# A change to a kernel

A Trainium2 kernel in Tile. Each change is traced through the code before it is run; then its result is given, and at the end why.

## The inputs

From the reference program:

~~~python
D_MODEL = 2048
BATCH = 1
SEQ = 256
DEPTH = 1
ATT_WIDTH = D_MODEL // 2
ATT_HEAD_DIM = 64
ATT_HEADS = ATT_WIDTH // ATT_HEAD_DIM
ATT_KV_HEADS = 4
ATT_KV_WIDTH = ATT_KV_HEADS * ATT_HEAD_DIM
WINDOW = 128
ATT_BLOCK = 128
ML_WIDTH = D_MODEL // 2
ML_HEADS = 4
ML_HEAD_DIM = ML_WIDTH // ML_HEADS
ML_CHUNK = 64
CONV_WIDTH = 4
F_BIAS_LO = 3.0
F_BIAS_HI = 6.0
N_BRANCHES = 2
PEER_HEADS = 8
N_KEYS = 128
N_EXPERTS = N_KEYS * N_KEYS
PEER_KEY_DIM = 128
PEER_TOPK_HALF = 16
PEER_TOPK = 16
PEER_TOKEN_BLOCK = 128
EPS = 1e-6
NEG_INF = -1e30
IN_SIZES = (ATT_WIDTH, ATT_KV_WIDTH, ATT_KV_WIDTH,
            ML_WIDTH, ML_WIDTH, ML_WIDTH, ML_WIDTH, ML_HEADS, ML_HEADS,
            N_BRANCHES * D_MODEL)
IN_WIDTH = sum(IN_SIZES)
F_OFFSET = ATT_WIDTH + 2 * ATT_KV_WIDTH + 4 * ML_WIDTH + ML_HEADS
kernel_name = "hybrid_swa_mlstm_peer_block"
_drawn_inputs = setup_inputs
def setup_inputs(seed: int = 0) -> dict:
    key = jax.random.key(seed)
    ks = jax.random.split(key, 20)
    f32 = jnp.float32
    def nrm(k, shape, scale):
        return jax.random.normal(k, shape, f32) * scale
    Dp = DEPTH
    b_in = nrm(ks[3], (Dp, IN_WIDTH), 0.02)
    b_in = b_in.at[:, F_OFFSET:F_OFFSET + ML_HEADS].add(jnp.linspace(F_BIAS_LO, F_BIAS_HI, ML_HEADS))
    return {
        "x": nrm(ks[0], (BATCH, SEQ, D_MODEL), 1.0),
        "norm_mix_g": 1.0 + nrm(ks[1], (Dp, D_MODEL), 0.02),
        "w_in": nrm(ks[2], (Dp, D_MODEL, IN_WIDTH), D_MODEL ** -0.5),
        "b_in": b_in,
        "conv_w": nrm(ks[4], (Dp, CONV_WIDTH, 2 * ML_WIDTH), CONV_WIDTH ** -0.5),
        "conv_b": nrm(ks[5], (Dp, 2 * ML_WIDTH), 0.02),
        "q_norm_g": 1.0 + nrm(ks[6], (Dp, ATT_HEAD_DIM), 0.02),
        "k_norm_g": 1.0 + nrm(ks[7], (Dp, ATT_HEAD_DIM), 0.02),
        "sinks": nrm(ks[8], (Dp, ATT_HEADS), 0.5),
        "ml_norm_g": 1.0 + nrm(ks[9], (Dp, ML_WIDTH), 0.02),
        "w_proj_att": nrm(ks[10], (Dp, ATT_WIDTH, D_MODEL), ATT_WIDTH ** -0.5),
        "w_proj_ml": nrm(ks[11], (Dp, ML_WIDTH, D_MODEL), ML_WIDTH ** -0.5),
        "w_out": nrm(ks[12], (Dp, D_MODEL, D_MODEL), D_MODEL ** -0.5),
        "norm_ffn_g": 1.0 + nrm(ks[13], (Dp, D_MODEL), 0.02),
        "w_peer_q": nrm(ks[14], (Dp, D_MODEL, PEER_HEADS * 2 * PEER_KEY_DIM), D_MODEL ** -0.5),
        "peer_keys": nrm(ks[15], (Dp, PEER_HEADS, 2, N_KEYS, PEER_KEY_DIM), PEER_KEY_DIM ** -0.5),
        "peer_u": nrm(ks[16], (Dp, N_EXPERTS, D_MODEL), D_MODEL ** -0.5),
        "peer_v": nrm(ks[17], (Dp, N_EXPERTS, D_MODEL), PEER_HEADS ** -0.5),
    }
def setup_inputs(seed=0):
    import zlib
    import numpy as np
    out = dict(_drawn_inputs(seed))
    spreads = {}
    factors = {'norm_mix_g': 2.693,
     'conv_b': 36.402,
     'q_norm_g': 6.733,
     'k_norm_g': 6.597,
     'sinks': 143.628,
     'ml_norm_g': 15.082,
     'norm_ffn_g': 13.741}
    for name, (base, spread) in spreads.items():
        noise = np.random.default_rng([zlib.crc32(name.encode()), seed]).standard_normal(out[name].shape)
        drawn = base * np.exp(spread * noise) if base else spread * noise
        out[name] = __import__('jax').numpy.asarray(drawn.astype(out[name].dtype))
    for name, factor in factors.items():
        out[name] = (out[name] * factor).astype(out[name].dtype)
    return out
~~~

## The kernel

This version passes the check below. Parts that the changes do not touch are left out, as marked.

~~~python
from contextlib import ExitStack
import concourse.bass as bass
import concourse.tile as tile
from concourse import mybir
from concourse._compat import with_exitstack
from concourse.masks import make_identity
F32 = mybir.dt.float32
F32R = mybir.dt.float32r
U32 = mybir.dt.uint32
I32 = mybir.dt.int32
AF = mybir.ActivationFunctionType
OP = mybir.AluOpType
AX = mybir.AxisListType
PSUM = bass.MemoryType.PSUM
DRAM = bass.MemoryType.DRAM
P = 128
T = 256
NT = T // P
D = 2048
KT = D // P
AH, AKV, DH = 16, 4, 64
MH, MD = 4, 256
PH, NK, TOPK = 8, 128, 16
NE = NK
EPS = 1e-6
NEG = -1e30
LOW = -3.0e38
HU = 1024
QU = 512
SP = 32
ND = T - SP
PARTS = P // SP
HD = D // PARTS
ROW = 0.75
@with_exitstack
def hybrid_block_kernel(ctx: ExitStack, tc: tile.TileContext, a, out):
    nc = tc.nc
    V, S, G, PE = nc.vector, nc.scalar, nc.gpsimd, nc.tensor
    cst = ctx.enter_context(tc.tile_pool(name="cst", bufs=1))
    strm = ctx.enter_context(tc.tile_pool(name="strm", bufs=4))
    xx = ctx.enter_context(tc.tile_pool(name="xx", bufs=1))
    dram = ctx.enter_context(tc.tile_pool(name="dram", bufs=1, space=DRAM))
    pmm = ctx.enter_context(tc.tile_pool(name="pmm", bufs=4, space=PSUM))
    psd = ctx.enter_context(tc.tile_pool(name="psd", bufs=4, space=PSUM))
    def pool(stack, name, bufs=1):
        return stack.enter_context(tc.tile_pool(name=name, bufs=bufs, reuse_waits="tile"))
    S.preload_act_table_set("natural_log_exp_and_others")
    ident = cst.tile([P, P], F32, name="ident")
    make_identity(nc, ident)
    ones = cst.tile([P, P], F32, name="ones")
    V.memset(ones, 1.0)
    rb = cst.tile([P, T], F32, name="rb")
    rcol = cst.tile([P, NT], F32, name="rcol")
    gcol = cst.tile([P, 2 * KT], F32, name="gcol")
    nc.sync.dma_start(gcol, a["gcol"])
    def rows(src, n):
        return bass.AP(tensor=src.tensor, offset=src.offset, ap=[[0, P], [1, n]])
    def rsqrt_(dst, src, tmp, n):
        V.tensor_scalar(src, src, 1.0 / n, EPS, op0=OP.mult, op1=OP.add)
        S.activation(dst, src, AF.Ln)
        S.activation(dst, dst, AF.Exp, scale=-0.5)
        V.tensor_mul(tmp, dst, dst)
        V.tensor_mul(tmp, tmp, src)
        V.tensor_scalar(tmp, tmp, -0.5, 1.5, op0=OP.mult, op1=OP.add)
        V.tensor_mul(dst, dst, tmp)
    def sigm(dst, src, nbias=0.0):
        S.activation(dst, src, AF.Exp, scale=-1.0, bias=nbias)
        V.tensor_scalar(dst, dst, 1.0, 1e38, op0=OP.add, op1=OP.min)
        sh = list(dst.shape)
        r = wk.tile(sh, F32, name=f"sr{sh[1]}", bufs=2)
        S.activation(r, dst, AF.Ln)
        S.activation(r, r, AF.Exp, scale=-1.0)
        V.tensor_mul(dst, dst, r)
        V.scalar_tensor_tensor(dst, dst, 2.0, r, op0=OP.subtract, op1=OP.mult, reverse0=True)
    def split(hi, lo, src):
        S.activation(hi, src, AF.Copy)
        V.tensor_sub(lo, src, hi.bitcast(F32))
    def load(src):
        raw = strm.tile([P, HU], F32, name="raw")
        nc.sync.dma_start(raw, src)
        return raw
    def parts_of(raw):
        hi = strm.tile([P, HU], F32R, name="hi", bufs=2)
        lo = strm.tile([P, HU], F32R, name="lo", bufs=2)
        split(hi, lo, raw)
        return hi, lo
    side, later, rows_todo = [], [], []
    pace = [0.0, 0.0]
    row_rate = [0.0]
    def cost(x):
        return x[0] if isinstance(x, tuple) else 1.0
    def tick():
        x = side.pop(0)
        f = x[1] if isinstance(x, tuple) else x
        if callable(f):
            f()
        elif next(f, f) is None:
            side.insert(min(1, len(side)), x)
    def flush():
        while later:
            later.pop(0)()
    def drain():
        flush()
        while side:
            tick()
    def step(parts, consume, rate):
# ... lines 107 to 111 left out
        pace[0] = min(pace[0] + rate, 4.0)
# ... lines 113 to 118 left out
        while side and pace[0] >= cost(side[0]):
            pace[0] -= cost(side[0])
            tick()
    def run(units, rate=1.0):
        ready = None
        for u in units:
            nxt = (parts_of(load(u[0])), u[1])
            if ready:
                step(*ready, rate)
            ready = nxt
        if ready:
            step(*ready, rate)
    def ws_units(src, X, evac, kts=KT):
        st = {}
        per = HU // P
        def consume(h):
            def f(parts):
                if h == 0:
                    st["ps"] = pmm.tile([P, QU], F32, name="mm")
                ps = st["ps"]
                hi, lo = parts
                for j in range(per):
                    k = h * per + j
                    w = slice(j * P, (j + 1) * P)
                    PE.matmul(ps, hi[:, w], X[:, k].rearrange("p s t -> p (s t)"), start=(k == 0), stop=False)
                for j in range(per):
                    k = h * per + j
                    w = slice(j * P, (j + 1) * P)
                    PE.matmul(ps[:, :T], lo[:, w], X[:, k, 0], start=False, stop=(k == kts - 1))
                if h == kts // per - 1:
                    evac(ps)
            return f
        return [(src[:, h * HU:(h + 1) * HU], consume(h)) for h in range(kts // per)]
    def wm_units(src, X, evac, pre):
# ... lines 153 to 155 left out
        def consume(h):
            def f(parts):
                if h == 0:
                    st["ps"] = [pmm.tile([P, QU], F32, name="mm") for _ in range(NT)]
                    pre()
                hi, lo = [[part[:, q * QU:(q + 1) * QU] for q in range(per)] for part in parts]
                todo = [(q, t) for q in range(per) for t in range(NT)]
                for q, t in todo:
                    k = h * per + q
                    ts = slice(t * P, (t + 1) * P)
                    PE.matmul(st["ps"][t], xh[:, k, ts], hi[q], start=(k == 0), stop=False)
                    PE.matmul(st["ps"][t], xl[:, k, ts], hi[q], start=False, stop=False)
                for q, t in todo:
                    k = h * per + q
                    ts = slice(t * P, (t + 1) * P)
                    PE.matmul(st["ps"][t], xh[:, k, ts], lo[q], start=False, stop=(k == KT - 1))
                if h == KT // per - 1:
                    for t in range(NT):
                        evac(t, st["ps"][t])
            return f
        return [(src[:, h * HU:(h + 1) * HU], consume(h)) for h in range(KT // per)]
    def total(dst, a_, b_):
        S.activation(dst, b_, AF.Copy)
        V.tensor_add(dst, a_, dst)
    def finish_norm(acc):
        ps = psd.tile([P, QU], F32, name="sd")
        PE.matmul(ps[:, :T], ones, acc, start=True, stop=True)
        nv = wk.tile([P, T], F32, name="nv", tag="b1", bufs=NB["b1"])
        nsc = wk.tile([P, T], F32, name="nsc", tag="b1", bufs=NB["b1"])
        S.activation(nv, ps[:, :T], AF.Copy)
        rsqrt_(rb, nv, nsc, D)
        pc = psd.tile([P, QU], F32, name="sd")
        for t in range(NT):
            PE.transpose(pc[:, t * P:(t + 1) * P], rb[:, t * P:(t + 1) * P], ident)
        V.tensor_copy(rcol, pc[:, 0:T:P])
    x1d = dram.tile([T, D], F32, name="x1d")
    xgd = dram.tile([P, KT, ND], F32, name="xgd")
    exd = dram.tile([SP, PH * TOPK], F32, name="exd")
    X = xx.tile([P, KT, 2, T], F32R, name="X")
    mixer = ExitStack()
    mg = pool(mixer, "mg", 1)
    acol = mg.tile([P, 2 * KT * 6 + 2 * KT], F32, name="acol")
# ... lines 198 to 203 left out
    at = mg.tile([P, KT // 2, 2, T], F32R, name="at")
    mlx = mg.tile([P, KT // 2, 2, T], F32R, name="mlx")
    sqa = mg.tile([P, T], F32, name="sqa")
    wk = pool(mixer, "wk", 2)
    NB = {"b4": 4, "b2": 3, "b1": 6}
    mixs = ExitStack()
    mix = pool(mixs, "mix", 1)
    nbg = mg.tile([P, 2 * KT], F32, name="nbg")
    def load_x(c):
        xt = wk.tile([P, 4, T], F32, name="xt", tag="b4", bufs=NB["b4"])
        nc.sync.dma_start(xt, a["xT"][:, c * 4:(c + 1) * 4])
        return xt
    def norm_x(c):
        xt = xts[c]
        for j in range(4):
            k = c * 4 + j
            sq = wk.tile([P, T], F32, name="sq", tag="b1", bufs=NB["b1"])
# ... lines 221 to 228 left out
            xg = wk.tile([P, T], F32, name="xg", tag="b1", bufs=NB["b1"])
            V.tensor_scalar(xg, xt[:, j], gcol[:, k:k + 1], None, op0=OP.mult)
            split(X[:, k, 0], X[:, k, 1], xg)
    bgt = mix.tile([2 * MH, 1], F32, name="bgt")
    diff = mix.tile([P, P], F32, name="diff")
    tri = mix.tile([P, P], F32, name="tri")
    mskT = mix.tile([P, P], F32, name="mskT")
    msk = mix.tile([P, 2, P], F32, name="msk")
    sel = mix.tile([MH, MH, P], F32, name="sel")
    snk = mix.tile([P, AH], F32, name="snk")
    def mixer_consts():
        nc.sync.dma_start(bgt, a["bgt"])
        G.iota(diff, pattern=[[1, P]], base=0, channel_multiplier=-1, allow_small_or_imprecise_dtypes=True)
        V.tensor_scalar(tri, diff, 0.0, None, op0=OP.is_ge)
        V.tensor_scalar(mskT, diff, 0.0, NEG, op0=OP.is_lt, op1=OP.mult)
        V.tensor_scalar(msk[:, 0], diff, 0.0, NEG, op0=OP.is_le, op1=OP.mult)
        V.tensor_scalar(msk[:, 1], diff, 0.0, NEG, op0=OP.is_gt, op1=OP.mult)
        V.tensor_copy(sel, ident[:MH, :MH].unsqueeze(2).to_broadcast([MH, MH, P]))
        nc.sync.dma_start(snk, rows(a["sinks"], AH))
    gt = mix.tile([P, NT, 2 * MH], F32, name="gt")
    cc = mix.tile([P, 3, MH], F32, name="cc")
    em = mix.tile([P, NT, MH], F32, name="em")
    mr = [mix.tile([MH, 3, P], F32, name=f"mr{i}") for i in range(2)]
    mrow = mr[1]
    def evac_if(ps):
        rows_ = mix.tile([2 * MH, T], F32, name="ifr")
# ... lines 255 to 257 left out
        S.activation(rows_, rows_, AF.Identity, bias=bgt)
        def turn_gates():
            gps = psd.tile([P, QU], F32, name="sd")
            for t in range(NT):
                PE.transpose(gps[:, t * 8:t * 8 + 8], rows_[:, t * P:(t + 1) * P], ident[:2 * MH, :2 * MH])
            V.tensor_copy(gt, gps[:, 0:16].rearrange("p (t g) -> p t g", g=8))
            side.append(gate_chain())
        later.append(turn_gates)
    def gate_chain():
        fg = gt[:, :, 4:8]
        ig = gt[:, :, 0:4]
        lf = mix.tile([P, NT, MH], F32, name="lf")
        lft = mix.tile([P, NT, MH], F32, name="lft")
        V.tensor_scalar(lft, fg, -1.0, None, op0=OP.mult)
        V.tensor_max(lft, lft, fg)
        S.activation(lft, lft, AF.Exp, scale=-1.0)
        S.activation(lft, lft, AF.Ln, bias=1.0)
        V.tensor_scalar(lf, fg, 0.0, None, op0=OP.min)
        V.tensor_sub(lf, lf, lft)
        yield
        bps = psd.tile([P, QU], F32, name="sd")
# ... lines 279 to 281 left out
        bt = mix.tile([P, NT, MH], F32, name="bt")
# ... lines 283 to 286 left out
        cps = psd.tile([P, QU], F32, name="sd")
# ... lines 288 to 291 left out
        r0 = mix.tile([MH, 1], F32, name="r0")
# ... lines 293 to 304 left out
        mps = psd.tile([P, QU], F32, name="sd")
# ... lines 306 to 309 left out
        S.activation(em, em, AF.Exp, scale=-1.0)
    zqk = mix.tile([P, KT, T + 3], F32, name="zqk")
    G.memset(zqk[:, :, 0:3], 0.0)
    mqk = zqk[:, :, 3:]
    def conv(n):
        z = zqk[:, n]
        ac = wk.tile([P, T], F32, name="ac", tag="b1", bufs=NB["b1"])
        S.activation(ac, z[:, 0:T], AF.Identity, bias=cb[:, n:n + 1], scale=cw[:, n, 0:1])
        for j in range(1, 4):
            V.scalar_tensor_tensor(ac, z[:, j:j + T], cw[:, n, j:j + 1], ac, op0=OP.mult, op1=OP.add)
        e = wk.tile([P, T], F32, name="e", tag="b1", bufs=NB["b1"])
        sigm(e, ac)
        V.tensor_mul(mqk[:, n], ac, e)
    def evac_conv(n):
        def f(ps):
            total(mqk[:, n], ps[:, :T], ps[:, T:])
            V.tensor_mul(mqk[:, n], mqk[:, n], rb)
            later.append(lambda: S.activation(mqk[:, n], mqk[:, n], AF.Identity, bias=bz[:, n:n + 1]))
            side.append(lambda: conv(n))
        return f
# ... lines 330 to 344 left out
    p2 = parts_of(raws[2])
# ... lines 346 to 352 left out
    units = []
# ... lines 354 to 358 left out
    aqk = mix.tile([P, NT, 1280], F32, name="aqk", tag="aqk")
    av = mix.tile([P, NT, 256], F32, name="av")
    v1 = mix.tile([P, NT, MH, MD + 1], F32, name="v1")
    V.memset(v1[:, :, :, MD:MD + 1], 1.0)
    bt_cur = {}
    def pre_bias(b):
        def f():
            t = wk.tile([P, QU], F32, name="bb")
            nc.sync.dma_start(t, rows(a["bm"][b:b + 1], QU))
            bt_cur[b] = t
        return f
# ... lines 370 to 372 left out
            def stt(dst, sl):
                V.scalar_tensor_tensor(dst, ps[:, sl] if len(dst.shape) == 2 else
                                       ps[:, sl].rearrange("p (h d) -> p h d", d=MD),
                                       rcol[:, t:t + 1],
                                       bb[:, sl] if len(dst.shape) == 2 else
                                       bb[:, sl].rearrange("p (h d) -> p h d", d=MD),
                                       op0=OP.mult, op1=OP.add)
# ... lines 380 to 389 left out
    units = []
# ... lines 391 to 393 left out
    NQ = AH + AKV
    ss = mix.tile([P, NT, NQ], F32, name="ss")
    sst = mix.tile([P, NT, NQ], F32, name="sst")
    rq = mix.tile([P, NT, NQ], F32, name="rq")
    for t in range(NT):
        for g in range(5):
            sqt = wk.tile([P, 4, DH], F32, name="sq", tag="b1", bufs=NB["b1"])
# ... lines 401 to 404 left out
    qkT = mg.tile([P, AH // 2 + AKV, T], F32, name="qkT", tag="gA")
    qT = qkT[:, 0:AH // 2]
    kT = qkT[:, AH // 2:]
    for t in range(NT):
        ts = slice(t * P, (t + 1) * P)
        for g in range(4):
            src = aqk[:, t, g * 256:(g + 1) * 256].rearrange("p (h d) -> p h d", d=DH)
            V.tensor_mul(src, src, rq[:, t, g * 4:(g + 1) * 4].unsqueeze(2).to_broadcast([P, 4, DH]))
            ps = psd.tile([P, QU], F32, name="sd")
# ... lines 414 to 417 left out
        kd = wk.tile([P, AKV, 2, DH], F32, name="kd", tag="b2", bufs=NB["b2"])
# ... lines 419 to 421 left out
        ps = psd.tile([P, QU], F32, name="sd")
# ... lines 423 to 425 left out
    def attend(t, g):
# ... lines 427 to 429 left out
        s2 = wk.tile([P, 4, T], F32, name="s2", tag="b4", bufs=NB["b4"])
        for hp in range(2):
            ps = psd.tile([P, QU], F32, name="sd")
# ... lines 433 to 444 left out
        mx = wk.tile([P, 3, 4], F32, name="mx")
# ... lines 446 to 457 left out
        po = psd.tile([P, QU], F32, name="sd")
        blocks = range(k0 // P, NT)
        for kb in blocks:
            pt = psd.tile([P, QU], F32, name="sd")
# ... lines 462 to 464 left out
            pT = wk.tile([P, 4, P], F32, name="pT", tag="b2", bufs=NB["b2"])
# ... lines 466 to 476 left out
    mo = mix.tile([P, NT, MH * MD], F32, name="mo", tag="aqk")
    units = []
# ... lines 479 to 482 left out
    mlg = mix.tile([P, MH * MD], F32, name="mlg")
# ... lines 484 to 489 left out
    def mlstm_head(h):
        pm = psd.tile([P, QU], F32, name="sd")
        PE.matmul(pm[:, 0:T], sel[:, h], mrow[:, 0:NT].rearrange("h t q -> h (t q)"), start=True, stop=True)
        yield
        dT = wk.tile([P, 3, P], F32, name="dT")
# ... lines 495 to 499 left out
        ps = psd.tile([P, QU], F32, name="sd")
# ... lines 501 to 508 left out
        sc = MD ** -0.5
# ... lines 510 to 512 left out
        hv = wk.tile([P, NT, MD], F32, name="hv", tag="b2", bufs=NB["b2"])
        sm = wk.tile([P, 4, NT], F32, name="sm")
        yield
        for t in range(NT):
            pn = psd.tile([P, QU], F32, name="sd")
# ... lines 518 to 531 left out
            sq = wk.tile([P, T], F32, name="sq", tag="b1", bufs=NB["b1"])
# ... lines 533 to 538 left out
        pt = psd.tile([P, QU], F32, name="sd")
# ... lines 540 to 546 left out
    gA = mg.tile([P, KT, T], F32, name="gA", tag="gA")
    def sig(dst, ps, n):
        total(dst, ps[:, :T], ps[:, T:])
        V.tensor_mul(dst, dst, rb)
        later.append(lambda: sigm(dst, dst, nbg[:, n:n + 1]))
    def evac_gA(n):
        return lambda ps: sig(gA[:, n], ps, n)
    gm = {}
    def evac_gM(n):
        def f(ps):
            gm[n] = wk.tile([P, T], F32, name="gm", tag="b1", bufs=NB["b1"])
            sig(gm[n], ps, KT + n)
        return f
    def evac_pA(n):
        def f(ps):
            s = wk.tile([P, T], F32, name="pa", tag="b1", bufs=NB["b1"])
            total(s, ps[:, :T], ps[:, T:])
            V.tensor_mul(gA[:, n], s, gA[:, n])
        return f
    def evac_pM(n):
        def f(ps):
            s = wk.tile([P, T], F32, name="pm", tag="b1", bufs=NB["b1"])
            total(s, ps[:, :T], ps[:, T:])
            V.tensor_mul(gm[n], s, gm[n])
            V.tensor_add(gm[n], gm[n], gA[:, n])
            split(mx_[:, n, 0], mx_[:, n, 1], gm[n])
        return f
    units = []
    for n in range(KT):
        units += ws_units(a["w_g"][n], X, evac_gA(n))
    for n in range(KT):
        units += ws_units(a["w_pa"][n], at, evac_pA(n), kts=KT // 2)
    run(units, 1.0)
    drain()
    mixs.close()
    late = pool(mixer, "late", 1)
    mx_ = late.tile([P, KT, 2, T], F32R, name="mx_")
    units = []
    for n in range(KT + 1):
# ... lines 586 to 590 left out
        units += ws_units(a["w_pm"][n], mlx, evac_pM(n), kts=KT // 2)
    run(units)
    X2 = xx.tile([P, KT, 2, T], F32R, name="X")
    stage = {}
    def turn_x1(n, x1, so):
        pt = psd.tile([P, QU], F32, name="sd")
        for t in range(NT):
            PE.transpose(pt[:, t * P:(t + 1) * P], x1[:, t * P:(t + 1) * P], ident)
        V.tensor_copy(so[:, :, (n % 4) * P:(n % 4 + 1) * P],
                      pt[:, 0:T].rearrange("p (t d) -> p t d", d=P))
        if n % 4 == 3:
            c0 = (n - 3) * P
            nc.sync.dma_start(x1d[:, c0:c0 + QU].rearrange("(t p) d -> p t d", p=P), so)
    def evac_out(n):
        def f(ps):
            if n % 4 == 0:
                stage["x"] = wk.tile([P, 4, T], F32, name="xt", tag="b4", bufs=NB["b4"])
                nc.sync.dma_start(stage["x"], a["xT"][:, n:n + 4])
                stage["o"] = wk.tile([P, NT, QU], F32, name="xo", tag="b4", bufs=NB["b4"])
# ... lines 610 to 612 left out
            sq = wk.tile([P, T], F32, name="sq", tag="b1", bufs=NB["b1"])
            S.activation(sq, x1, AF.Square)
            if n == 0:
                G.tensor_copy(sqa, sq)
            else:
                G.tensor_add(sqa, sqa, sq)
            xg = wk.tile([P, T], F32, name="xg", tag="b1", bufs=NB["b1"])
            V.tensor_scalar(xg, x1, gcol[:, KT + n:KT + n + 1], None, op0=OP.mult)
            split(X2[:, n, 0], X2[:, n, 1], xg)
            S.dma_start(xgd[:, n], xg[:, SP:])
            later.append(lambda so=stage["o"]: turn_x1(n, x1, so))
        return f
    units = []
    for n in range(KT):
        units += ws_units(a["w_o"][n], mx_, evac_out(n))
    run(units)
    flush()
    finish_norm(sqa)
    mixer.close()
    exc = pool(ctx, "exc", 1)
    NS = PH * TOPK
    iot = ones
    G.iota(iot, pattern=[[1, P]], base=0, channel_multiplier=0, allow_small_or_imprecise_dtypes=True)
    gT = exc.tile([P, T], F32, name="gT")
    ngT = exc.tile([P, T], F32, name="ngT")
    i0T = exc.tile([P, T], F32, name="i0T")
    i1T = exc.tile([P, T], F32, name="i1T")
    part = exc.tile([P, 1], F32, name="part")
    for c in range(PARTS):
        V.memset(part[c * SP:(c + 1) * SP], float(c))
    pair = exc.tile([P, SP], F32, name="pair")
    V.tensor_reduce(pair, ident.rearrange("p (c t) -> p t c", c=PARTS), axis=AX.X, op=OP.add)
    NSL = 6
    slab = [exc.tile([P, HD], F32, name=f"slab{j}") for j in range(NSL)]
    NA = 80
    wA = exc.tile([P, NA, ND], F32, name="wA")
    eb = pool(ctx, "eb", 2)
    def load_xg():
        nc.sync.dma_start(wA[:, 0:KT], xgd)
    def norm_xg(c):
        xs = wA[:, 4 * c:4 * c + 4]
        V.tensor_mul(xs, xs, rb[:, SP:].unsqueeze(1).to_broadcast([P, 4, ND]))
    side += [(0.1, load_xg)] + [(1.0, lambda c=c: norm_xg(c)) for c in range(KT // 4)]
    second = []
    tks = ExitStack()
    tk = pool(tks, "tk", 1)
    keysT = tk.tile([P, 2 * PH, NK], F32, name="keysT", tag="keysT")
    nc.sync.dma_start(keysT, a["keysT"])
    sc = tk.tile([P, NT, 2 * PH, NK], F32, name="sc")
    st_ = tk.tile([P, NT, 2 * PH, TOPK], F32, name="st_")
    it_ = tk.tile([P, NT, 2 * PH, TOPK], U32, name="it_")
    itf = tk.tile([P, NT, 2 * PH, TOPK], F32, name="itf")
    def top16(vals, ov, oi):
        V.max(out=ov[:, 0:8], in_=vals)
        V.max_index(oi[:, 0:8], ov[:, 0:8], vals)
        V.match_replace(vals, ov[:, 0:8], vals, LOW)
        V.max(out=ov[:, 8:16], in_=vals)
        V.max_index(oi[:, 8:16], ov[:, 8:16], vals)
    def score(n, q):
        p2 = psd.tile([P, QU], F32, name="sd")
        for t in range(NT):
            PE.matmul(p2[:, t * NK:(t + 1) * NK], q[:, t * P:(t + 1) * P], keysT[:, n], start=True, stop=True)
        S.activation(sc[:, :, n], p2[:, 0:NT * NK].rearrange("p (t k) -> p t k", k=NK), AF.Copy)
        for t in range(NT):
            (side, second)[t].append((1.7, lambda t=t: top16(sc[:, t, n], st_[:, t, n], it_[:, t, n])))
    def evac_q(n):
        def g(ps):
            q = eb.tile([P, T], F32, name="z")
            total(q, ps[:, :T], ps[:, T:])
            V.tensor_mul(q, q, rb)
            later.append(lambda: score(n, q))
        return lambda ps: later.append(lambda: g(ps))
    W = [wA, None]
    def wv(i):
        return W[0][:, i] if i < NA else W[1][:, i - NA]
    done = {"tok": 0, "e": 0}
    def sum_u(i, ps):
        z = eb.tile([P, ND], F32, name="z")
        total(z, ps[:, :ND], ps[:, ND:2 * ND])
        later.append(lambda: act_u(i, z))
    def act_u(i, z):
        k = done["tok"]
        if k < ND:
            S.activation(wv(i)[:, k:], z[:, k:], AF.Gelu)
        if k > 0:
            S.activation(z[:, :k], z[:, :k], AF.Gelu)
            V.tensor_mul(wv(i)[:, :k], wv(i)[:, :k], z[:, :k])
        done["e"] = i + 1
    own = {}
    def u_units(i0, i1):
        st = {}
        per = HU // P
        def consume(i, h):
            def f(parts):
                Xn = own["Xn"]
                if h == 0:
                    st["ps"] = pmm.tile([P, QU], F32, name="mm")
                ps = st["ps"]
                hi, lo = parts
                for j in range(per):
                    k = h * per + j
                    w = slice(j * P, (j + 1) * P)
                    PE.matmul(ps[:, :2 * ND], hi[:, w], Xn[:, k].rearrange("p s t -> p (s t)"),
                              start=(k == 0), stop=False)
                for j in range(per):
                    k = h * per + j
                    w = slice(j * P, (j + 1) * P)
                    PE.matmul(ps[:, :ND], lo[:, w], Xn[:, k, 0], start=False, stop=(k == KT - 1))
                if h == KT // per - 1:
                    later.append(lambda: sum_u(i, ps))
            return f
        return [(a["u"][i][:, h * HU:(h + 1) * HU], consume(i, h)) for i in range(i0, i1) for h in range(KT // per)]
    E0 = 66
    a16 = tk.tile([P, TOPK], F32, name="a16")
    G.iota(a16, pattern=[[1, TOPK]], base=0, channel_multiplier=0, allow_small_or_imprecise_dtypes=True)
    ts_ = tk.tile([P, PH, TOPK], F32, name="ts_")
    po_ = tk.tile([P, PH, TOPK], U32, name="po_")
    ab = tk.tile([P, 2, PH, TOPK], U32, name="ab")
    abf = tk.tile([P, 2, PH, TOPK], F32, name="abf")
    pf = tk.tile([P, PH, TOPK], F32, name="pf")
    iv = tk.tile([P, 3, NS], F32, name="iv")
    gs = tk.tile([P, 2, PH], F32, name="gs")
    NC = 4 * TOPK + 12 * 4
    def pick16(t, h):
        cd = tk.tile([P, NC], F32, name="cd", bufs=2)
        s0, s1 = st_[:, t, 2 * h], st_[:, t, 2 * h + 1]
        for o, a0, a1, nb in ((0, 0, 4, TOPK), (4 * TOPK, 4, TOPK, 4)):
            n = a1 - a0
            V.tensor_tensor(cd[:, o:o + n * nb].rearrange("p (a b) -> p a b", b=nb),
                            s0[:, a0:a1].unsqueeze(2).to_broadcast([P, n, nb]),
                            s1[:, 0:nb].unsqueeze(1).to_broadcast([P, n, nb]), op=OP.add)
        top16(cd, ts_[:, h], po_[:, h])
    def decode(t):
        V.tensor_copy(itf[:, t], it_[:, t])
        V.tensor_scalar(ab[:, 0], po_, 4, None, op0=OP.logical_shift_right)
        V.tensor_scalar(ab[:, 1], po_, 2, None, op0=OP.logical_shift_right)
        V.tensor_copy(abf, ab)
        V.tensor_copy(pf, po_)
        fa, fb = abf[:, 0], abf[:, 1]
        V.scalar_tensor_tensor(fa, fb, -12.0, fa, op0=OP.add, op1=OP.max)
        V.scalar_tensor_tensor(fb, fa, -16.0, pf, op0=OP.mult, op1=OP.add)
        V.scalar_tensor_tensor(pf, fa, -4.0, pf, op0=OP.mult, op1=OP.add)
        V.scalar_tensor_tensor(fb, pf, -48.0, fb, op0=OP.add, op1=OP.max)
    HG = PH // 2
    def lookup(t, c, g):
        hs = slice(g * HG, (g + 1) * HG)
        sh = [P, HG, TOPK, TOPK]
        oh = own["oh"][:, g]
        V.tensor_tensor(oh, abf[:, c, hs].unsqueeze(3).to_broadcast(sh),
                        a16.unsqueeze(1).unsqueeze(1).to_broadcast(sh), op=OP.is_equal)
        src = itf[:, t].rearrange("p (h c) k -> p c h k", c=2)[:, c, hs]
        G.tensor_mul(oh, oh, src.unsqueeze(2).to_broadcast(sh))
        yield
        V.tensor_reduce(iv[:, c, g * HG * TOPK:(g + 1) * HG * TOPK], oh, axis=AX.X, op=OP.add)
    def gates(t):
        gv = iv[:, 2].rearrange("p (h k) -> p h k", k=TOPK)
        V.tensor_sub(gv, ts_, ts_[:, :, 0:1].to_broadcast([P, PH, TOPK]))
        S.activation(gv, gv, AF.Exp)
        V.tensor_reduce(gs[:, 0], gv, axis=AX.X, op=OP.add)
        V.reciprocal(gs[:, 1], gs[:, 0])
        V.tensor_mul(gv, gv, gs[:, 1].unsqueeze(2).to_broadcast([P, PH, TOPK]))
    def turn(t):
        pi = psd.tile([P, QU], F32, name="sd")
        for c in range(3):
            PE.transpose(pi[:, c * P:(c + 1) * P], iv[:, c], ident)
        V.tensor_copy(i0T[:, t * P:(t + 1) * P], pi[:, 0:P])
        V.tensor_scalar(i1T[:, t * P:(t + 1) * P], pi[:, P:2 * P], -1.0, None, op0=OP.mult)
        V.tensor_copy(gT[:, t * P:(t + 1) * P], pi[:, 2 * P:3 * P])
        V.tensor_scalar(ngT[:, t * P:(t + 1) * P], pi[:, 2 * P:3 * P], -1.0, None, op0=OP.mult)
    keep = tc.keep_in_program_order
    tables = {"u": a["ur"], "v": a["v"].rearrange("e (c d) -> (e c) d", d=HD)}
    def turn_to_grid():
        own["Xn"] = xx.tile([P, KT, 2, ND], F32R, name="X")
        for c in range(KT // 4):
            k = slice(4 * c, 4 * c + 4)
            split(own["Xn"][:, k, 0], own["Xn"][:, k, 1], wA[:, k])
    own["x"] = exc.tile([P, HD], F32, name="ox")
    own["ixf"] = slab[NSL - 2][:, 0:NS]
    own["dots"] = exc.tile([P, NS], F32, name="odots")
    own["ix"] = exc.tile([P, NS], U32, name="oix")
    own["zt"] = exc.tile([P, SP], F32, name="ozt")
    def fetch(table, s):
        ix = own["ix"]
        keep(G.indirect_dma_start(out=slab[s % NSL], out_offset=None, in_=tables[table],
                                  in_offset=bass.IndirectOffsetOnAxis(ap=ix[:, s:s + 1], axis=0)))
    def quarter_rows(dst, src):
        for c in range(PARTS):
            G.dma_start(dst[c * SP:(c + 1) * SP], src[:, c * HD:(c + 1) * HD])
    def own_x():
        quarter_rows(own["x"], x1d[0:SP])
        g = a["grow"]
        quarter_rows(slab[NSL - 1], bass.AP(tensor=g.tensor, offset=g.offset, ap=[[0, SP], [1, D]]))
    def own_index():
        V.tensor_mul(own["x"], own["x"], slab[NSL - 1])
        ef = tk.tile([SP, NS], F32, name="ef")
        V.scalar_tensor_tensor(ef, iv[0:SP, 0], float(NK), iv[0:SP, 1], op0=OP.mult, op1=OP.add)
        G.dma_start(exd, ef)
        for c in range(PARTS):
            G.dma_start(own["ixf"][c * SP:(c + 1) * SP], exd)
    def own_rows():
        V.tensor_scalar(own["ixf"], own["ixf"], float(PARTS), part, op0=OP.mult, op1=OP.add)
        V.tensor_copy(own["ix"], own["ixf"])
        for s in range(NSL):
            fetch("u", s)
        rows_todo.extend([lambda s=s: dot(s) for s in range(NS)])
    def dot(s):
        sl = slab[s % NSL]
        (V.scalar_tensor_tensor(sl, sl, 1.0, own["x"], op0=OP.mult, op1=OP.mult,
                                    accum_out=own["dots"][:, s:s + 1]))
        if s + NSL < NS:
            fetch("u", s + NSL)
    def own_weights():
        zt, wt, wgt = own["zt"], slab[0][:, 0:NS], own["dots"]
        zp = psd.tile([P, QU], F32, name="sd")
        PE.matmul(zp[:, 0:SP], own["dots"], pair, start=True, stop=True)
        yield
        V.tensor_mul(zt, zp[:, 0:SP], rb[:, 0:SP])
        S.activation(zt, zt, AF.Gelu)
        V.tensor_mul(wt.rearrange("p (c t) -> p c t", c=PARTS), zt.unsqueeze(1).to_broadcast([P, PARTS, SP]),
                     gT[:, 0:SP].unsqueeze(1).to_broadcast([P, PARTS, SP]))
        yield
        wp = psd.tile([P, QU], F32, name="sd")
        PE.transpose(wp[:, 0:NS], wt, ident)
        V.tensor_copy(wgt, wp[:, 0:NS])
        for s in range(NSL):
            fetch("v", s)
    def add_row(s):
        w = own["dots"][:, s:s + 1]
        if s == 0:
            (V.tensor_scalar(own["x"], slab[0], w, None, op0=OP.mult))
        else:
            (V.scalar_tensor_tensor(own["x"], slab[s % NSL], w, own["x"], op0=OP.mult, op1=OP.add))
        if s + NSL < NS:
            fetch("v", s + NSL)
    def choose():
        own["oh"] = tk.tile([P, 2, HG, TOPK, TOPK], F32, name="oh", tag="keysT")
        for t in range(NT):
            if t:
                side.extend(second)
            side.extend([(1.9, lambda t=t, h=h: pick16(t, h)) for h in range(PH)])
            side.extend([(2.6, lambda t=t: decode(t)), (0.9, lambda t=t: gates(t))])
            side.extend([(1.2, lookup(t, c, g)) for c in range(2) for g in range(2)])
            side.append((1.3, lambda t=t: turn(t)))
            if t == 0:
                side.extend([(1.0, own_index)] + [(1.0, lambda: None)] * 3 + [(0.5, own_rows)])
        own_x()
    def first(f, u):
        def g(parts):
            f()
            u[1](parts)
        return (u[0], g)
    row_rate[0] = 0.5
    dve_order = tc.manual_schedule(engines={mybir.EngineType.DVE})
    dve_order.__enter__()
    units = []
    for n in range(2 * PH):
        units += ws_units(a["w_pq"][n], X2, evac_q(n))
    ue = u_units(0, E0)
    ue[0] = first(turn_to_grid, ue[0])
    ue[2] = first(choose, ue[2])
    run(units + ue, 1.0)
    drain()
    tks.close()
    wpool = pool(ctx, "wpool", 1)
    W[1] = wpool.tile([P, NE - NA, ND], F32, name="wB")
    TG = 4
    def scatter(t0):
        A = eb.tile([P, TG, NK], F32, name="A")
        B = eb.tile([P, TG, NK], F32, name="B")
        V.tensor_tensor(A, iot.unsqueeze(1).to_broadcast([P, TG, NK]),
                        i0T[:, t0:t0 + TG].unsqueeze(2).to_broadcast([P, TG, NK]), op=OP.is_equal)
        for j in range(TG):
            t = t0 + j
            S.activation(B[:, j], iot, AF.Square, bias=i1T[:, t:t + 1])
            S.activation(B[:, j], B[:, j], AF.Relu, bias=gT[:, t:t + 1], scale=ngT[:, t:t + 1])
        yield
        ps = psd.tile([P, TG, NK], F32, name="sd")
        for j in range(TG):
            PE.matmul(ps[:, j], B[:, j], A[:, j], start=True, stop=True)
        yield
        m = done["e"]
        c0 = t0 - SP
        for s, (lo, hi) in enumerate(((0, NA), (NA, NE))):
            for x0, x1, mul in ((lo, min(max(m, lo), hi), True), (max(min(m, hi), lo), hi, False)):
                if x1 <= x0:
                    continue
                dst = W[s][:, x0 - lo:x1 - lo, c0:c0 + TG]
                src = ps[:, :, x0:x1].rearrange("p t i -> p i t")
                if mul:
                    V.tensor_mul(dst, src, dst)
                else:
                    S.activation(dst, src, AF.Copy)
        done["tok"] = c0 + TG
    side += [(0.7, scatter(t0)) for t0 in range(SP, T, TG)]
    left = 2 * (NE - E0) - 6
    row_rate[0] = len(rows_todo) / left
    run(u_units(E0, NE), (ROW * len(rows_todo) + 2.1 * len(side)) / left)
    drain()
    while rows_todo:
        rows_todo.pop(0)()
    NB2 = HU // P
    NR = 8
    EG = 4
    ring = xx.tile([P, NR, 2, ND], F32R, name="X")
# ... lines 917 to 920 left out
    oT = [eb.tile([P, 2, ND], F32, name="oT", tag="AB"[j % 2]) for j in range(NB2 // 2)]
# ... lines 922 to 924 left out
    def load_x1():
        nc.sync.dma_start(x1[0:n0, 0], x1d[SP:P])
        nc.sync.dma_start(x1[:, 1], x1d[P:T])
        for c in range(PARTS):
            nc.sync.dma_start(x1s[c * SP:(c + 1) * SP], x1d[0:SP, c * HD:(c + 1) * HD])
    acc = {}
    def split_w(i):
        e = slice(i % NR, i % NR + EG)
        src = W[0][:, i:i + EG] if i < NA else W[1][:, i - NA:i - NA + EG]
        split(ring[:, e, 0], ring[:, e, 1], src)
    def v_consume(i, h):
        def f(parts):
            if i == 0:
                acc[h] = [(psd, pmm)[j % 2].tile([P, QU], F32, name=("sd", "mm")[j % 2]) for j in range(NB2)]
            if i % EG == 1:
                split_w((i - 1 + EG) % NE)
            hi, lo = parts
            both = ring[:, i % NR].rearrange("p s t -> p (s t)")
            for j in range(NB2):
                PE.matmul(acc[h][j][:, :2 * ND], hi[:, j * P:(j + 1) * P], both, start=(i == 0), stop=False)
            for j in range(NB2):
                PE.matmul(acc[h][j][:, :ND], lo[:, j * P:(j + 1) * P], ring[:, i % NR, 0],
                          start=False, stop=(i == NE - 1))
            if i == NE - 1:
                for j in range(NB2):
                    total(outT[h][j], acc[h][j][:, :ND], acc[h][j][:, ND:2 * ND])
        return f
    def finish(q):
        for t in range(NT):
            n = n0 if t == 0 else P
            pt = (psd, pmm)[t].tile([P, QU], F32, name=("sd", "mm")[t])
            for b in range(4):
                src = outT[q // 2][q % 2 * 4 + b]
                PE.transpose(pt[0:n, b * P:(b + 1) * P], src[:, 0:n] if t == 0 else src[:, n0:], ident)
            o = x1[0:n, t, q * QU:(q + 1) * QU]
            V.tensor_add(o, pt[0:n], o)
            nc.sync.dma_start(out[SP:P, q * QU:(q + 1) * QU] if t == 0 else out[P:T, q * QU:(q + 1) * QU], o)
    def own_out():
        V.tensor_add(own["x"], own["x"], x1s)
        for c in range(PARTS):
            nc.sync.dma_start(out[0:SP, c * HD:(c + 1) * HD], own["x"][c * SP:(c + 1) * SP])
    units = [(a["v"][i * P:(i + 1) * P, h * HU:(h + 1) * HU], v_consume(i, h)) for h in range(2) for i in range(NE)]
    ow = own_weights()
    next(ow), next(ow), next(ow, None)
    split_w(0)
    rows_todo += [lambda s=s: add_row(s) for s in range(NS)]
    row_rate[0] = NS / (len(units) - 12)
    pace[1] = 0.0
    units[NE + 40] = first(load_x1, units[NE + 40])
    units[-3] = first(own_out, units[-3])
    run(units)
    flush()
    assert not rows_todo
    for q in range(4):
        finish(q)
    dve_order.__exit__(None, None, None)
def kernel(**inputs):
    import numpy as np
    import concourse.bacc as bacc
    from concourse.bass_utils import run_bass_kernel_spmd
    z = {k: np.asarray(v)[0] for k, v in inputs.items()}
    cut = np.cumsum([0, 1024, 256, 256, 1024, 1024, 1024, 1024, 4, 4, 4096])
    w, b = z["w_in"], z["b_in"]
    def cols(m, i, j=None):
        return m[..., cut[i]:cut[i + 1 if j is None else j]]
    def stat(m):
        k, n = m.shape
        return np.ascontiguousarray(
            m.reshape(k // P, P, n // P, P).transpose(2, 1, 0, 3)).reshape(n // P, P, k)
    def col(v):
        return v.reshape(-1, P).T
    wt = np.concatenate([cols(w, 0, 3), cols(w, 5, 7)], axis=1)
    bm = np.concatenate([cols(b, 0, 3), cols(b, 5, 7)])
    cw = z["conv_w"]
    acol = np.concatenate([
        col(cols(b, 3, 5)),
        cw.reshape(4, KT, P).transpose(2, 1, 0).reshape(P, KT * 4),
        col(z["conv_b"]),
        col(cols(b, 9)),
        np.tile(z["q_norm_g"], 2)[:, None], np.tile(z["k_norm_g"], 2)[:, None],
        np.zeros((P, 94), np.float32)], axis=1)
    arrays = {
        "xT": z["x"].T.reshape(KT, P, T).transpose(1, 0, 2),
        "gcol": np.concatenate([col(z["norm_mix_g"]), col(z["norm_ffn_g"])], axis=1),
        "acol": acol,
        "w_if": stat(np.pad(cols(w, 7, 9), ((0, 0), (0, P - 8))))[0],
        "bgt": cols(b, 7, 9)[:, None],
        "sinks": z["sinks"][None],
        "mlg": z["ml_norm_g"][None],
        "w_qk": stat(cols(w, 3, 5)),
        "w_g": stat(cols(w, 9)),
        "w_tok": wt.reshape(KT, P, 7, QU).transpose(2, 1, 0, 3).reshape(7, P, KT * QU),
        "bm": bm.reshape(7, QU),
        "w_pa": stat(z["w_proj_att"]),
        "w_pm": stat(z["w_proj_ml"]),
        "w_o": stat(z["w_out"]),
        "w_pq": stat(z["w_peer_q"]),
        "keysT": z["peer_keys"].reshape(2 * PH, NK, P).transpose(2, 0, 1),
        "u": z["peer_u"].reshape(NE, P, KT, P).transpose(0, 3, 2, 1).reshape(NE, P, D),
        "ur": z["peer_u"].reshape(PARTS * NE * P, HD),
        "grow": z["norm_ffn_g"][None],
        "v": z["peer_v"],
    }
    arrays = {k: np.ascontiguousarray(v) for k, v in arrays.items()}
    nc = bacc.Bacc("TRN2", target_bir_lowering=False, num_devices=1)
    aps = {k: nc.dram_tensor(k, v.shape, mybir.dt.from_np(v.dtype), kind="ExternalInput").ap()
           for k, v in arrays.items()}
    o = nc.dram_tensor("out", (T, D), F32, kind="ExternalOutput").ap()
    with tile.TileContext(nc) as tc:
        hybrid_block_kernel(tc, aps, o)
    r = run_bass_kernel_spmd(nc, [arrays], core_ids=[0])
    return r.results[0]["out"].reshape(1, T, D)
~~~

## The check

Each version is built for the chip and then run in the instruction-level simulator with its race detector on. The run must end, and the outputs must be finite and agree with the reference within bounds. A version can fail by a data race, a semaphore race, a deadlock, NaN or inf, wrong values, a read of memory that it has not written, or a refusal by the build. The simulator fills memory that was never written with NaN and refuses most reads of bytes that still belong to an earlier tile. Tile gives a tile its slot at its first write; tiles of one tag take their slots in the order in which the code first writes them, while other ready work may be reordered; a deadlock over slots is found when the kernel is built.

## Change 1, to the kernel above

~~~diff
--- before.py
+++ after.py
@@ -634,7 +634,6 @@
     iot = ones
     G.iota(iot, pattern=[[1, P]], base=0, channel_multiplier=0, allow_small_or_imprecise_dtypes=True)
     gT = exc.tile([P, T], F32, name="gT")
-    ngT = exc.tile([P, T], F32, name="ngT")
     i0T = exc.tile([P, T], F32, name="i0T")
     i1T = exc.tile([P, T], F32, name="i1T")
     part = exc.tile([P, 1], F32, name="part")
@@ -652,7 +651,7 @@
     def norm_xg(c):
         xs = wA[:, 4 * c:4 * c + 4]
         V.tensor_mul(xs, xs, rb[:, SP:].unsqueeze(1).to_broadcast([P, 4, ND]))
-    side += [(0.1, load_xg)] + [(1.0, lambda c=c: norm_xg(c)) for c in range(KT // 4)]
+    load_xg()
     second = []
     tks = ExitStack()
     tk = pool(tks, "tk", 1)
@@ -672,9 +671,13 @@
         p2 = psd.tile([P, QU], F32, name="sd")
         for t in range(NT):
             PE.matmul(p2[:, t * NK:(t + 1) * NK], q[:, t * P:(t + 1) * P], keysT[:, n], start=True, stop=True)
-        S.activation(sc[:, :, n], p2[:, 0:NT * NK].rearrange("p (t k) -> p t k", k=NK), AF.Copy)
-        for t in range(NT):
-            (side, second)[t].append((1.7, lambda t=t: top16(sc[:, t, n], st_[:, t, n], it_[:, t, n])))
+        def take():
+            S.activation(sc[:, :, n], p2[:, 0:NT * NK].rearrange("p (t k) -> p t k", k=NK), AF.Copy)
+            later.append(rank)
+        def rank():
+            for t in range(NT):
+                (side, second)[t].append((1.7, lambda t=t: top16(sc[:, t, n], st_[:, t, n], it_[:, t, n])))
+        later.append(take)
     def evac_q(n):
         def g(ps):
             q = eb.tile([P, T], F32, name="z")
@@ -722,7 +725,7 @@
                     later.append(lambda: sum_u(i, ps))
             return f
         return [(a["u"][i][:, h * HU:(h + 1) * HU], consume(i, h)) for i in range(i0, i1) for h in range(KT // per)]
-    E0 = 66
+    E0 = 58
     a16 = tk.tile([P, TOPK], F32, name="a16")
     G.iota(a16, pattern=[[1, TOPK]], base=0, channel_multiplier=0, allow_small_or_imprecise_dtypes=True)
     ts_ = tk.tile([P, PH, TOPK], F32, name="ts_")
@@ -772,14 +775,14 @@
         V.reciprocal(gs[:, 1], gs[:, 0])
         V.tensor_mul(gv, gv, gs[:, 1].unsqueeze(2).to_broadcast([P, PH, TOPK]))
     def turn(t):
+        later.append(lambda: turn_pe(t))
+    def turn_pe(t):
         pi = psd.tile([P, QU], F32, name="sd")
         for c in range(3):
             PE.transpose(pi[:, c * P:(c + 1) * P], iv[:, c], ident)
         V.tensor_copy(i0T[:, t * P:(t + 1) * P], pi[:, 0:P])
-        V.tensor_scalar(i1T[:, t * P:(t + 1) * P], pi[:, P:2 * P], -1.0, None, op0=OP.mult)
+        V.tensor_copy(i1T[:, t * P:(t + 1) * P], pi[:, P:2 * P])
         V.tensor_copy(gT[:, t * P:(t + 1) * P], pi[:, 2 * P:3 * P])
-        V.tensor_scalar(ngT[:, t * P:(t + 1) * P], pi[:, 2 * P:3 * P], -1.0, None, op0=OP.mult)
-    keep = tc.keep_in_program_order
     tables = {"u": a["ur"], "v": a["v"].rearrange("e (c d) -> (e c) d", d=HD)}
     def turn_to_grid():
         own["Xn"] = xx.tile([P, KT, 2, ND], F32R, name="X")
@@ -793,8 +796,8 @@
     own["zt"] = exc.tile([P, SP], F32, name="ozt")
     def fetch(table, s):
         ix = own["ix"]
-        keep(G.indirect_dma_start(out=slab[s % NSL], out_offset=None, in_=tables[table],
-                                  in_offset=bass.IndirectOffsetOnAxis(ap=ix[:, s:s + 1], axis=0)))
+        G.indirect_dma_start(out=slab[s % NSL], out_offset=None, in_=tables[table],
+                             in_offset=bass.IndirectOffsetOnAxis(ap=ix[:, s:s + 1], axis=0))
     def quarter_rows(dst, src):
         for c in range(PARTS):
             G.dma_start(dst[c * SP:(c + 1) * SP], src[:, c * HD:(c + 1) * HD])
@@ -854,7 +857,7 @@
             side.extend([(1.2, lookup(t, c, g)) for c in range(2) for g in range(2)])
             side.append((1.3, lambda t=t: turn(t)))
             if t == 0:
-                side.extend([(1.0, own_index)] + [(1.0, lambda: None)] * 3 + [(0.5, own_rows)])
+                side.extend([(1.0, own_index)] + [(1.0, lambda: None)] * 4 + [(0.5, own_rows)])
         own_x()
     def first(f, u):
         def g(parts):
@@ -862,15 +865,17 @@
             u[1](parts)
         return (u[0], g)
     row_rate[0] = 0.5
-    dve_order = tc.manual_schedule(engines={mybir.EngineType.DVE})
-    dve_order.__enter__()
+    in_order = tc.manual_schedule()
+    in_order.__enter__()
     units = []
     for n in range(2 * PH):
         units += ws_units(a["w_pq"][n], X2, evac_q(n))
     ue = u_units(0, E0)
     ue[0] = first(turn_to_grid, ue[0])
-    ue[2] = first(choose, ue[2])
-    run(units + ue, 1.0)
+    ue[4] = first(choose, ue[4])
+    for c in range(KT // 4):
+        units[20 + 2 * c] = first(lambda c=c: norm_xg(c), units[20 + 2 * c])
+    run(units + ue, 1.1)
     drain()
     tks.close()
     wpool = pool(ctx, "wpool", 1)
@@ -883,8 +888,7 @@
                         i0T[:, t0:t0 + TG].unsqueeze(2).to_broadcast([P, TG, NK]), op=OP.is_equal)
         for j in range(TG):
             t = t0 + j
-            S.activation(B[:, j], iot, AF.Square, bias=i1T[:, t:t + 1])
-            S.activation(B[:, j], B[:, j], AF.Relu, bias=gT[:, t:t + 1], scale=ngT[:, t:t + 1])
+            G.tensor_scalar(B[:, j], iot, i1T[:, t:t + 1], gT[:, t:t + 1], op0=OP.is_equal, op1=OP.mult)
         yield
         ps = psd.tile([P, TG, NK], F32, name="sd")
         for j in range(TG):
@@ -906,10 +910,8 @@
     side += [(0.7, scatter(t0)) for t0 in range(SP, T, TG)]
     left = 2 * (NE - E0) - 6
     row_rate[0] = len(rows_todo) / left
-    run(u_units(E0, NE), (ROW * len(rows_todo) + 2.1 * len(side)) / left)
-    drain()
-    while rows_todo:
-        rows_todo.pop(0)()
+    rate2 = (ROW * len(rows_todo) + 2.1 * len(side)) / left
+    units2 = u_units(E0, NE)
     NB2 = HU // P
     NR = 8
     EG = 4
@@ -964,20 +966,30 @@
         for c in range(PARTS):
             nc.sync.dma_start(out[0:SP, c * HD:(c + 1) * HD], own["x"][c * SP:(c + 1) * SP])
     units = [(a["v"][i * P:(i + 1) * P, h * HU:(h + 1) * HU], v_consume(i, h)) for h in range(2) for i in range(NE)]
+    def begin_v():
+        flush()
+        while side or later:
+            drain()
+        while rows_todo:
+            rows_todo.pop(0)()
+        split_w(0)
+        row_rate[0] = 0.0
+    def begin_rows():
+        rows_todo.extend([lambda s=s: add_row(s) for s in range(NS)])
+        row_rate[0] = NS / (len(units) - 24)
+        pace[1] = 0.0
     ow = own_weights()
-    next(ow), next(ow), next(ow, None)
-    split_w(0)
-    rows_todo += [lambda s=s: add_row(s) for s in range(NS)]
-    row_rate[0] = NS / (len(units) - 12)
-    pace[1] = 0.0
+    for j, f in ((0, begin_v), (1, lambda: next(ow)), (3, lambda: next(ow)), (5, lambda: next(ow, None)),
+                 (7, begin_rows)):
+        units[j] = first(f, units[j])
     units[NE + 40] = first(load_x1, units[NE + 40])
     units[-3] = first(own_out, units[-3])
-    run(units)
+    run(units2 + units, rate2)
     flush()
     assert not rows_todo
     for q in range(4):
         finish(q)
-    dve_order.__exit__(None, None, None)
+    in_order.__exit__(None, None, None)
 def kernel(**inputs):
     import numpy as np
     import concourse.bacc as bacc
~~~

### Trace

1. The hunks, in diff order.
- `ngT` is dropped from pool `exc`.
- `load_xg()` runs at once (DMA `xgd` to `wA[:, 0:16]`), and the four `norm_xg` entries leave `side`.
- `score` splits into matmul, `take` (ACT copy of `p2`, tag `sd`) and `rank`, through `later`.
- `E0` goes from 66 to 58.
- `turn` defers to `turn_pe`, and `i1T` is now positive.
- `keep` goes from `fetch`.
- One more no-op precedes `own_rows`.
- `manual_schedule()` covers all engines instead of DVE only.
- `choose` moves to `ue[4]`, `norm_xg` to units 20, 22, 24, 26, and the rate becomes 1.1.
- In `scatter`, `B` is built by one GpSimd `tensor_scalar`.
- The run and drain between the u phase and the v phase go. `begin_v`, the three `next(ow)` and `begin_rows` are attached to v units 0, 1, 3, 5, 7, and one run covers `units2 + units`.

2. Removed `ngT`. Its only readers were the Relu's `scale=ngT[...]` and its writer in `turn`, and both are gone. Closed.

3. `load_xg` and `norm_xg`. Does anything read `wA[:, 0:16]` before it is normalised? `xgd` is written in `evac_out`, whose run ends before `finish_norm`, and `rb` is final there. The w_pq phase has 16 × 2 = 32 units, so units 20 to 26 precede `ue[0]` (unit 32), where `turn_to_grid` reads `wA[:, k]`. The data is present and multiplied by `rb` first. Closed.

4. GpSimd operand check. `G.tensor_scalar(B[:, j], iot, i1T[:, t:t + 1], gT[:, t:t + 1], op0=OP.is_equal, op1=OP.mult)` has SBUF operands only: `iot` is `ones` refilled by iota, and both scalars are F32 `[P, 1]`. With positive `i1T` the value is gT where the key equals i1 and 0 elsewhere, as the Square/Relu pair gave. `i1T` has no other printed reader. Legal and equal.

5. `score`. `p2` now lives from one deferred call to the next. Could the `sd` tag (4 slots) run out here? `take` is appended right after the matmuls and reads `p2`, then `rank` releases top16 to the lists. Other `sd` users in this phase are `turn_pe` and one more score at a time, so no more than about two are open. `rank` is appended only after the copy into `sc` has been written. Closed.

6. `turn_pe` deferral. Two questions arise: is `iv` overwritten before the transpose, and does `tks.close()` come before the last `turn_pe`? For t = 0, after `turn` come own_index, four no-ops, own_rows, then 16 entries of `second` and 8 of `pick16` before `gates(1)` writes `iv[:, 2]`. That is roughly 50 cost units, which is dozens of steps. For t = 1, the work after `ue[4]` is about 35 + 57 = 92 cost units, against (116 − 4) × 1.1 = 123 less what the dot rows take. `turn(1)` likely still falls due before the run ends, provided `step` flushes `later`. That body is left out, so this stays dependent on it. `drain` alone would not flush a late `turn_pe`, because it flushes before it ticks. No fault is shown.

7. `scatter`. Tags `A` and `B` have two slots each. `tick` reinserts a generator at index 1, so s0 and s1 alternate, and both reach their matmuls before s2 starts. Each holds one `sd` slot. Closed.

8. `begin_v` at v unit 0. It flushes and drains until `side` and `later` are empty, then pops every dot row, then runs `split_w(0)`. The last `sum_u` and `act_u` are appended to `later` and completed by `flush` if they are still there when `begin_v` is called; `split_w(0)` reads only experts 0 to 3. `ring` takes the slot of tag `X` after all reads of `Xn` have been issued. Weight readiness for `split_w(0)` is met.

9. The other moved block, `own_weights`. Formerly all three `next(ow)` ran before `run(units)`, when nothing in the v phase had touched PSUM. Now they are wrapped around units 1, 3 and 5. `first` calls `f()` and then `u[1](parts)`, so the order is: unit 0 is begin_v then `v_consume(0, 0)`; unit 1 is `next(ow)` then `v_consume(1, 0)`.
- `units` is built `for h in range(2) for i in range(NE)`, so units 0 to 127 are h = 0, i = 0 to 127.
- At i = 0: `acc[h] = [(psd, pmm)[j % 2].tile(...) for j in range(NB2)]`, with NB2 = 1024 / 128 = 8. Even j gives four `sd` tiles and odd j gives four `mm` tiles. Unit 0's matmuls with `start=(i == 0)` write all eight, so all eight slots are taken.
- `psd` has `bufs=4` and `pmm` has `bufs=4`, one bank each. The Trainium skill gives 8 banks per partition, so PSUM has nothing spare.

10. When does an `sd` slot come free? The readers of `acc[0]` are the `total(outT[h][j], ...)` calls under `if i == NE - 1`, at unit 127. Until then PE keeps accumulating into all eight tiles: unit 1 with `start=False`, and the last with `stop` at i = 127. No release precedes that.

11. First trip of `ow`, at unit 1: `zp = psd.tile([P, QU], F32, name="sd")`, then `PE.matmul(zp[:, 0:SP], own["dots"], pair, start=True, stop=True)`. This first write needs a fifth `sd` slot. The first four belong to `acc[0][0]`, `[2]`, `[4]`, `[6]`, released only after unit 127. Could PE pass over the matmul to reach the rest of the accumulation? `tc.manual_schedule()` is entered for all engines and left only after the `finish` loop, so the matmul on `zp` stands ahead of every matmul of units 1 to 127 on PE. It waits for the totals, the totals wait for those matmuls, and the matmuls wait behind it. That is a cycle.

12. Could a looser order escape it? `next(ow)` at unit 5 writes a second `sd` tile, `wp`, and its copy yields the weights in `own["dots"]` that `add_row` needs. The first `add_row` entries stand among the h = 0 steps in DVE program order, ahead of the totals on DVE, so postponing the PE work would still close the loop. The left-out lines 917 to 924 come after the pools were opened with fixed `bufs`, and the printed `v_consume` fixes which tiles are taken. Nothing unseen alters the count.

13. Weighing. The arithmetic of `B`, the normalisation and the deferred copies hold. The left-out `step` leaves a small doubt about `turn_pe`, which no printed line turns into a fault. The slot cycle at v unit 1 is certain on every schedule: four `sd` slots are held by `acc[0]` until unit 127, and `zp` asks for a fifth at unit 1. The forecast is a deadlock over slots, found when the kernel is built, before any simulated value matters.

Verdict before the run: it deadlocks (chance of passing: 3 in 100).

### Result

The version deadlocked.

~~~text
DeadlockException: Deadlock detected!
Tile hi_15901 (needed by I-15903, InstActivation from kernel.py::76) is waiting for a slot of tag 'hi' (without tag= or offset=, a tile's tag is its name) of pool 'strm' (bufs=2); all of that tag's slots are held by hi_15838, hi_15873.
Tile sd_15877 (needed by I-15878, InstMatmult from kernel.py::830) is waiting for a slot of tag 'sd' (without tag= or offset=, a tile's tag is its name) of pool 'psd' (bufs=4); all of that tag's slots are held by sd_15844, sd_15846, sd_15848, sd_15850.
Tile raw_16013 (needed by I-16014, InstDMACopy from kernel.py::80) is waiting for a slot of tag 'raw' (without tag= or offset=, a tile's tag is its name) of pool 'strm' (bufs=4); all of that tag's slots are held by raw_15899, raw_15921, raw_15946, raw_15968.
If the tiles on a line above must be live at the same time, raise bufs= for their tag or give some of them another tag.
  line 1045, in kernel: with tile.TileContext(nc) as tc:
~~~

## Trying a fix

Steps 9 to 11 found it: `sd_15877`, wanted by I-15878 at line 830, is `zp`; the holders `sd_15844` to `sd_15850` are the even tiles of `acc[0]`. The waits for `hi_15901` and `raw_16013` follow. The repair must finish all three `next(ow)` before `v_consume(0, 0)`.

~~~diff
--- before.py
+++ after.py
@@ -973,4 +973,5 @@
         while rows_todo:
             rows_todo.pop(0)()
+        next(ow), next(ow), next(ow, None)
         split_w(0)
         row_rate[0] = 0.0
@@ -980,6 +981,5 @@
         pace[1] = 0.0
     ow = own_weights()
-    for j, f in ((0, begin_v), (1, lambda: next(ow)), (3, lambda: next(ow)), (5, lambda: next(ow, None)),
-                 (7, begin_rows)):
+    for j, f in ((0, begin_v), (7, begin_rows)):
         units[j] = first(f, units[j])
     units[NE + 40] = first(load_x1, units[NE + 40])
~~~

`zp` and `wp` now get their readers before `acc[0]` is first written, so four `sd` slots suffice. `begin_v` has finished the dot rows by then, and `begin_rows` at unit 7 still follows the weights. The merged run and the order on all engines stay. The remaining risk is values or races the deadlock hid, such as a late `turn_pe`, whose timing rests on the left-out part of `step`; a pass is likely. Chance of passing: 83 in 100.

The patched version passed the check.

The run confirms that `zp` and `wp` fit once they are read before `acc[0]` is written; the patched version was not run on a chip. The patch cures the fault: the three `next(ow)` run in `begin_v`. It gives up their spread over v units 1, 3 and 5, so PE meets that work ahead of unit 0's matmuls. The forecast's doubt about `turn_pe` concerns left-out lines and was no part of the patch.

## Why change 1 failed

Tile frees a slot only after its tile's last access, so a tile that asks for a held slot must not stand, in a fixed order, ahead of the work that leads to that access. The case rests on `bufs=4` and on `tc.manual_schedule()`. In the kernel before the change all three `next(ow)` stood before `run(units)`, which protected these lines.

On a chip. The build stops while the instructions are being ordered, so no program exists and nothing reaches a chip.

The trace in hindsight. Steps 9 to 11 decided it and hold: eight `acc` tiles against eight slots, kept to unit 127, with a further tile wanted at unit 1.

Recounted: 35.1 + 56.8 cost units against 112 × 1.1 = 123.2, less what the dot rows take, in step 6, and `wp` at unit 5 in step 12.

Step 6 rested partly on the left-out `step`. So did step 8, where it has `flush` complete the last `sum_u` and `act_u`: whether they are still in `later` when `begin_v` is called depends on that body. Step 12 set aside lines 917 to 924. The patched version keeps the deferred `turn_pe`, the GpSimd `B` and the early `load_xg`, so its pass bears those parts out in the simulator's check.

To carry over. When work that takes a tile is moved into a phase whose long-lived tiles fill every slot of the same tag, count the slots at the new place and find the last access that frees one. Under a fixed program order, a first write that stands ahead of work leading to that access, on the engine that does that work, closes a cycle.
